# A change to a kernel

A Trainium2 kernel in raw Bass. Each change is traced through the code before it is run; then its result is given, and at the end why.

## The inputs

From the reference program:

~~~python
D_MODEL = 1024
BATCH = 1
SEQ = 512
DEPTH = 1
N_META = 16
D_MIX = 2 * D_MODEL
D_SSD = D_MIX // 2
SSD_HEAD_DIM = 64
SSD_HEADS = D_SSD // SSD_HEAD_DIM
SSD_GROUPS = 2
SSD_HEADS_PER_GROUP = SSD_HEADS // SSD_GROUPS
SSD_STATE = 128
SSD_CONV = 4
SSD_CHUNK = 256
D_XBC = D_SSD + 2 * SSD_GROUPS * SSD_STATE
D_S5 = D_MIX - D_SSD
S5_GROUP_WIDTH = 16
S5_GROUPS = D_S5 // S5_GROUP_WIDTH
S5_STATE = 64
D_FF = 4 * D_MODEL
D_IN_PROJ = D_SSD + D_XBC + SSD_HEADS + D_S5
NORM_EPS = 1e-5
DT_MIN = 0.001
DT_MAX = 0.1
_first_inputs = first_inputs
_narrow_inputs = first_inputs
DEPTH_2 = 2
CTX_LEN = 256
GRID_W = 64
CONV_DIM = 512
CONV_K = 31
NA_HEADS = 8
HEAD_DIM = 64
NA_DIM = NA_HEADS * HEAD_DIM
NA_KH_MAX = 8
NA_KW = 16
ROPE_THETA = 10000.0
FFN_DIM = 2816
FFN_CONV_K = 3
N_BRANCH = 2
EPS = 1e-6
GLU_END = 2 * CONV_DIM
QKV_END = GLU_END + 3 * NA_DIM
IN_DIM = QKV_END + N_BRANCH * D_MODEL
_drawn_inputs = setup_inputs
def setup_inputs(seed=0):
    out = dict(first_inputs(seed))
    for name, value in second_inputs(seed + 1).items():
        if name != "x":
            out[name + "_2"] = value
    return out
def setup_inputs(seed=0):
    import zlib
    import numpy as np
    out = dict(_drawn_inputs(seed))
    spreads = {}
    factors = {'lam_re': 6.675,
     'ctx_2': 2.748,
     'norm1_g_2': 8.0,
     'conv_dw_b_2': 8.0,
     'conv_ln_g_2': 8.0,
     'conv_ln_b_2': 8.0,
     'na_rpb_2': 8.0,
     'norm2_g_2': 6.392,
     'ffn_dw_b_2': 6.896,
     'final_norm_g_2': 2.837}
    for name, (base, spread) in spreads.items():
        noise = np.random.default_rng([zlib.crc32(name.encode()), seed]).standard_normal(out[name].shape)
        drawn = base * np.exp(spread * noise) if base else spread * noise
        out[name] = jnp.asarray(drawn.astype(out[name].dtype))
    for name, factor in factors.items():
        out[name] = (out[name] * factor).astype(out[name].dtype)
    return out
~~~

## The kernel

This version passes the check below. Parts that the changes do not touch are left out, as marked.

~~~python
import itertools
import math
import numpy as np
import concourse.bass as bass
import concourse.mybir as mybir
from concourse.alu_op_type import AluOpType as ALU
F32 = mybir.dt.float32
F32R = mybir.dt.float32r
ACT = mybir.ActivationFunctionType
AX = mybir.AxisListType
P = 128
DM = 1024
NT = DM // P
SEQ, N_META = 512, 16
# ... lines 15 to 18 left out
CHUNK = 128
NCH = 5
FRONT = NCH * CHUNK - TM
# ... lines 22 to 41 left out
R = 4
# ... lines 43 to 59 left out
def vec_layout():
    at = 0
    for name, n in ([("g_mix", 8), ("cw0", 12), ("cw1", 12), ("cw2", 12), ("cw3", 12), ("cb", 12),
                     ("dtb", 1), ("alog", 1), ("dskip", 8), ("g_ssd", 8), ("b_glu", 16), ("g_s5", 8),
                     ("g_mlp", 8), ("g_final", 8), ("gf2", 8), ("c", 16), ("eps5", 1), ("eps6", 1), ("halfpi", 1), ("one", 1)]
                    + [(f"{n}{l}", k) for l in range(2) for n, k in
                       (("bada", 48), ("n1", 8), ("n2", 8), ("dw", 4 * KTAP), ("dwb", 4), ("lng", 4), ("lnb", 4),
                        ("fw0", 44), ("fw1", 44), ("fw2", 44), ("fb", 44))]):
        VEC[name] = (at, n)
# ... lines 69 to 76 stand in the diff
        self.first, self.taken = first, 0
    def part(self, passes):
        s = Steps(self.sem, self.names, self.taken)
        self.taken += passes
# ... lines 81 to 83 left out
    def past(self, step, i=0, back=0):
        return (i + (self.first + CREDIT - back)) * self.n + self.names.index(step) + 1
def build(nc, A, out, ud, yd, pd):
    base, K = 16640, 1024
    def at(name, shape, offset, dt=F32):
        assert base + offset + int(np.prod(shape[1:])) * 4 <= 229368, name
        return nc.alloc_sbuf_tensor_at(name, shape, dt, offset=base + offset, align_bytes=4)
    def sem(name):
        return nc.alloc_semaphore(name)
# ... lines 93 to 110 left out
    O_HH = O_X + 2 * XB
    O_HL = O_HH + 16 * K
# ... lines 113 to 115 left out
    O_C = O_HL + 16 * K
    cst = at("cst", [P, NCONST], O_C)
    O_V = O_C + NCONST * 4
    vec = at("vec", [P, NVEC], O_V)
# ... lines 120 to 126 left out
    SC = O_KC + 8 * K
    SA = SC + (-SC) % 512
    ps = nc.alloc_psum_tensor("ps", [P, 8, 512], F32)
    ident = cst[:, CONST["ident"]:CONST["ident"] + P]
# ... lines 131 to 137 stand in the diff
    def col(name, k=0):
        return vec[:, bass.ds(VEC[name][0] + k, 1)]
    def colr(name, n, k=0):
        return vec[:, VEC[name][0] + k:VEC[name][0] + k + n]
# ... lines 142 to 144 left out
    unit_done = [sem(f"unit_done{s}") for s in range(R)]
    acc_free = [sem(f"acc_free{s}") for s in range(R)]
    ada_landed = [sem(f"ada_landed{s}") for s in range(RA)]
# ... lines 148 to 153 stand in the diff
        return g % R, g // R + i * rb
    def raw_round(g, i=0, rb=0):
        return slot(g, i, rb)[1]
# ... lines 157 to 176 left out
    def split_hi(act, g, i=0, rb=0):
        if g >= N_UNITS or whole(g):
            return
        s, rnd = slot(g, i, rb)
        act.wait_ge(landed[s], (raw_round(g, i, rb) + 1) * 16)
        act.wait_ge(unit_done[s], rnd + 1)
        act.activation(whi[:, s], wraw[:, s], ACT.Copy).then_inc(hi_done[s], 1)
# ... lines 184 to 189 left out
    def pool_units(pool, U, n, per=4):
# ... lines 191 to 194 left out
    def act_units(act, U, n, per=4):
        def body(i):
            for j in range(per):
                split_hi(act, U + j + R, i, per // R)
# ... lines 199 to 209 left out
    def pe_unit(pe, g, i, rb, xh, xl, T, nk=8, dual=False, wide=False, c0=0, more=None, half=None):
# ... lines 211 to 213 left out
        def product(w, x, kt, start, stop):
# ... lines 215 to 217 left out
            if more:
                last = second(pe, s, w, more[x is xl], kt, start, stop)
# ... lines 220 to 238 left out
    def pe_quad(pe, g, i, rb, xh, xl, T, nk=8, hi=None, lo=None, wide=False, c0=0, more=None, between=None, held=None, early=None):
        tail = nk - 2
        def product(j, w, x, kt, start=False, stop=False):
# ... lines 242 to 244 left out
            if more:
                last = second(pe, s, w, more[x is xl], kt, start, stop)
            return last
        if whole(g):
            for kt in range(tail):
                if hi is not None:
# ... lines 251 to 258 left out
            for j in range(R):
                for kt in range(tail, nk):
                    if j == 0 and hi is not None:
# ... lines 262 to 268 left out
        for kt in range(tail):
# ... lines 270 to 272 left out
            if hi is not None:
# ... lines 274 to 278 left out
            if lo is not None:
# ... lines 280 to 296 left out
        for j in range(R):
            product(j, wlo, xh, tail - 1)
            for kt in range(tail, nk):
                if j == 0 and hi is not None:
# ... lines 301 to 303 left out
                if j == 0 and lo is not None:
# ... lines 305 to 308 left out
    def read_out(g, i=0, rb=0, back=0):
        return slot(g, i, rb)[1] + 2 - back
# ... lines 311 to 343 left out
    def norm_act(act, n, T, eps, split=True, shift=None, dst=None, sums=6, one=False):
        norm_root_act(act, n, T, eps, sums)
        if split:
            for kt in range(NT):
# ... lines 348 to 356 stand in the diff
                split_hi(act, R - 1)
    def root_ahead(act):
        act.activation(ahead[:, 0:1], col("eps6"), ACT.Sqrt)
    def norm_root_act(act, n, T, eps, sums=6):
        act.wait_ge(n_sum.sem, n_sum.past("sum", n))
        tail = T % P
        if sums is None:
            ins = act.activation(nst[:, 0, 0:R], ps[:, R:2 * R, 0:1].rearrange("p a b -> p (a b)"), ACT.Sqrt, bias=col(eps))
        elif T > P:
            ins = act.activation(nst[:, 0, 0:T // P], ps[:, sums, 0:T // P], ACT.Sqrt, bias=col(eps))
        if tail:
            ins = act.activation(nst[0:tail, 0, T // P:T // P + 1], ps[0:tail, 6, T // P:T // P + 1], ACT.Sqrt, bias=col(eps)[0:tail])
# ... lines 369 to 371 left out
    def norm_hi_act(act, n, kt, T, shift=None, dst=None, one=False):
# ... lines 373 to 385 left out
    def keep_busy(pe, bank, n):
        for _ in range(n):
            pe.matmul(ps[:, bank, 0:2 * P], ident, cst[:, 0:2 * P], start=True, stop=True)
# ... lines 389 to 391 left out
    def norm_last_sums_pe(pe, n, T):
        pe.wait_ge(n_acc.sem, n_acc.past("acc", squares(n) + NT - 2))
        for j, w in token_tiles(T):
            pe.matmul(ps[0:w, R + j, 0:1], nacc[:, j * P:j * P + w], ones[:, 0:1], start=True, stop=False)
        pe.wait_ge(n_sq.sem, n_sq.past("sq", squares(n) + NT - 1))
        for j, w in token_tiles(T):
            last = pe.matmul(ps[0:w, R + j, 0:1], nsq[:, (NT - 1) % 2, j * P:j * P + w], ones[:, 0:1], start=False, stop=True)
        last.then_inc(n_sum.sem, 1)
    def norm_sums_pe(pe, n, T, bank=6):
        pe.wait_ge(n_acc.sem, n_acc.past("acc", squares(n) + NT - 1))
        for j, w in token_tiles(T):
            last = pe.matmul(ps[0:w, bank, j:j + 1], nacc[:, j * P:j * P + w], ones[:, 0:1], start=True, stop=True)
        last.then_inc(n_sum.sem, 1)
    def norm_rows_pe(pe, n, T):
        pe.wait_ge(n_rec.sem, n_rec.past("rec", n))
        for j, w in token_tiles(T):
            for lo, hi in [(j * P, j * P + w)] if T <= 512 or j != 2 else [(256, 264), (264, 384)]:
                bank, at0 = (7, 0) if T <= 512 else (6, 0) if lo < HALF else (7, HALF)
                last = pe.matmul(ps[:, bank, lo - at0:hi - at0], nst[0:w, 1, j:j + 1].to_broadcast([w, P]),
                                 ident[0:w, lo - j * P:hi - j * P], start=True, stop=True)
        last.then_inc(n_row.sem, 1)
    def norm_dve(dve, n, src, T, gain, split=True, shift=None, dst=None, one=False):
# ... lines 414 to 434 left out
    def norm_scale_dve(dve, n, src, T, gain, shift=None, dst=None, one=False, also=None):
# ... lines 436 to 462 left out
    hi_before, lo_before, t_before, done, kept_lo, scaled_done = [], [], [], 0, 0, 0
    for name in NORM:
        t_before.append(scaled_done)
        scaled_done += 0 if "final" in name or name in RAW else NT
        hi_before.append(done)
        lo_before.append(kept_lo)
        done += 0 if "final" in name else NT
# ... lines 470 to 480 left out
    xbc = at("xbc", [P, XBC_TILES, NCH * CHUNK], SC + 4 * NT * TM)
    ad = at("ad", [16, 2, NCH * CHUNK], TB)
    sp1 = at("sp1", [16, 2], TB + 6144)
    adt = at("adt", [P, NCH, 2, 16], TB + 6208)
    nad = at("nad", [P, NCH, 16], TB + 6848)
    dte = at("dte", [P, NCH, 16], TB + 7168)
    dca = at("dca", [P, NCH, 16], TB + 7488)
# ... lines 488 to 503 left out
    def proj_act(act):
        for m in range(NT):
# ... lines 506 to 511 left out
            split_hi(act, U_U + m + R)
            act.wait_ge(acc_free[s], read_out(U_U + m))
# ... lines 514 to 518 left out
        split_hi(act, U_DT + R)
# ... lines 520 to 527 left out
        for m in range(XBC_TILES):
# ... lines 529 to 534 left out
            split_hi(act, U_XBC + m + R)
# ... lines 536 to 538 left out
        for m in range(NT):
# ... lines 540 to 542 left out
            if m < R:
                split_hi(act, U_Z + m + R)
    def proj_dve(dve):
# ... lines 546 to 561 left out
        dve.tensor_tensor_scan(ad[:, 0], keep, ad[:, 0], 0.0, ALU.mult, ALU.add).then_inc(s_dtd.sem, 1)
        for m in range(XBC_TILES):
            j = m % 4
            dve.wait_ge(acc_free[(U_XBC + m) % R], read_out(U_XBC + m))
# ... lines 566 to 575 left out
    ar = at("ar", [P, 512], O_C + 4 * CONST["keep"])
# ... lines 577 to 604 left out
    def ada_turn(pe, a):
        pe.wait_ge(f_r.sem, f_r.past("rows", a))
        pe.wait_ge(f_r.sem, f_r.past("ada", a, 1))
        pick = ident.rearrange("p (a b) -> p a b", a=4)[:, :, 0:2]
# ... lines 609 to 630 left out
    cbm = at("cbm", [P, 2, CHUNK], XS + 9216)
    st = at("st", [P, 2, 16, HEAD], XS + 10240)
    ce = at("ce", [P, 16, CHUNK], XS + 18432)
    eb = at("eb", [P, 16, CHUNK], XS + 26624)
    assert XS + 26624 == O_HH + K
    wd = at("wd", [P, 2, 16, CHUNK], O_H)
# ... lines 637 to 646 left out
    def chunk(c):
        return slice(c * CHUNK, (c + 1) * CHUNK)
# ... lines 649 to 652 left out
    def ssd_prologue_pe(pe):
        all_freed(pe, U_OUT1)
        pe.wait_ge(s_dtd.sem, s_dtd.past("dt"))
        for c in range(NCH):
            for k in range(2):
                pe.transpose(ps[:, 3, 64 + 32 * c + 16 * k:80 + 32 * c + 16 * k], ad[:, k, chunk(c)], ident[0:16, 0:16])
            end = (c + 1) * CHUNK - 1
            last = pe.matmul(ps[:, 3, 256 + 16 * c:272 + 16 * c], ad[:, 0, end:end + 1].to_broadcast([16, P]), ident[0:16, 0:16], start=True, stop=True)
        last.then_inc(d_pro.sem, 1)
    def ssd_turn_pe(pe, c):
        pe.wait_ge(s_xbc.sem, s_xbc.past("x", XBC_TILES - 1))
        pe.wait_ge(d_sv.sem, d_sv.past("sv", c, 1))
        for m in range(8):
            last = pe.transpose(ps[:, m // 4, (m % 4) * P:(m % 4 + 1) * P], xbc[:, m, chunk(c)], ident)
# ... lines 667 to 764 left out
    def ssd_act(act):
        act.wait_ge(d_scal.sem, d_scal.past("scal"))
        act.activation(dte[:, :], dte[:, :], ACT.Exp)
        act.activation(dca[:, :], ps[:, 3, 256:256 + 16 * NCH].rearrange("p (c h) -> p c h", c=NCH), ACT.Exp).then_inc(d_exps.sem, 1)
# ... lines 769 to 791 left out
    def ssd_pool(pool):
# ... lines 793 to 797 left out
        for c in range(1, NCH):
# ... lines 799 to 804 left out
            if c == NCH - 1:
                pool.wait_ge(d_wm.sem, d_wm.past("wm", 2 * (NCH - 1) - 1))
# ... lines 807 to 816 left out
    def ssd_clamp_dve(dve, c, q):
        dve.wait_ge(d_bc.sem, d_bc.past("bc", 4 * (c - 1) + q))
        dve.tensor_tensor(wd[:, c % 2, heads_of(q)], ps[:, 4 + q % 2].rearrange("p (h l) -> p h l", h=4),
                          adt[:, c, 0, heads_of(q)].unsqueeze(2).to_broadcast([P, 4, CHUNK]), ALU.min).then_inc(d_min.sem, 1)
# ... lines 821 to 826 left out
    def ssd_x_dve(dve, c):
        dve.wait_ge(d_xt.sem, d_xt.past("xt", c))
        last = dve.tensor_tensor(xdt[:, :], ps[:, 0:2].rearrange("p a (h d) -> p (a h) d", d=HEAD),
                                 adt[:, c, 1].unsqueeze(2).to_broadcast([P, 16, HEAD]), ALU.mult)
        if c:
            dve.wait_ge(d_tb.sem, d_tb.past("tb", c))
            dve.tensor_tensor(cbm[:, :], ps[:, 2, 256:512].rearrange("p (a b) -> p a b", a=2),
                              tri.unsqueeze(1).to_broadcast([P, 2, CHUNK]), ALU.mult).then_inc(d_cb.sem, 1)
# ... lines 835 to 849 left out
    def ssd_dve(dve):
# ... lines 851 to 859 left out
        for c in range(1, NCH):
# ... lines 861 to 873 left out
            for g in range(2):
                dve.wait_ge(d_w.sem, d_w.past("w", 2 * (c - 1) + g))
                w = wd[:, c % 2, group(g)]
                dve.tensor_tensor(w, w, cbm[:, g].unsqueeze(1).to_broadcast([P, 8, CHUNK]), ALU.mult).then_inc(d_wm.sem, 1)
# ... lines 878 to 890 left out
    def add_pe(pe, U, n, xh, xl, T, nk=8, hi=None, lo=None, more=None):
        pe_quad(pe, U, 0, 0, xh, xl, T, nk, hi=hi, lo=lo, more=more)
        loop(pe, n - 1, lambda i: [pe_unit(pe, U + R + j, i, 1, xh, xl, T, nk, more=more) for j in range(4)])
    def add_unit_dve(dve, g, i, rb, m, dst, T, gate=None, other=None, r=None):
# ... lines 895 to 908 left out
    def add_dve(dve, U, n, dst, T, gate=None, other=None):
        loop(dve, n, lambda i: [add_unit_dve(dve, U + j, i, 1, i * 4 + j, dst, T, gate, other) for j in range(4)])
        dve.drain()
    def add_norm_dve(dve, U, n, dst, T, gate=None):
# ... lines 913 to 918 left out
    def add_norm_act(act, U, n, src, T):
        added = lambda e, kt: e.wait_ge(acc_free[(U + kt) % R], read_out(U + kt))
# ... lines 921 to 980 left out
    LR, LI, LS, X1, X8, TH, NN, RR, CN, SN, MG, M8, DEN, AM, CR, CI, Q1, Q2 = range(18)
    E8 = 18
    def q(k):
        return pm[:, k]
# ... lines 985 to 994 left out
    def s5_exp_act(act):
        act.wait_ge(s_5in, 16)
        act.activation(q(LS), q(LS), ACT.Exp).then_inc(e_pa.sem, 1)
        act.wait_ge(e_pv.sem, e_pv.past("ls"))
        act.activation(q(MG), q(X1), ACT.Exp)
        act.activation(m8, q(X1), ACT.Exp, scale=8.0).then_inc(e_pa.sem, 1)
# ... lines 1001 to 1009 left out
    def s5_param_dve(dve):
# ... lines 1011 to 1015 left out
        dve.tensor_tensor(q(TH), q(LI), q(LS), ALU.mult).then_inc(e_pv.sem, 1)
# ... lines 1017 to 1028 left out
    def s5_powers_dve(dve):
        dve.wait_ge(e_pa.sem, e_pa.past("sin"))
# ... lines 1031 to 1081 left out
    def s5_load(sp, i):
        if i >= 3:
            sp.wait_ge(f_y.sem, f_y.past("y", i - 3))
        for k in range(LB):
            sp.dma_start(u3[i % 3][16 * k:16 * k + 16], ud[i].rearrange("(g h) (k c) -> k h g c", g=8, k=LB)[k]).then_inc(s_u3[i % 3], 16)
# ... lines 1087 to 1188 left out
    def s5_w_pe(pe, i):
        pe.wait_ge(f_a.sem, f_a.past("bat", i))
        pe.wait_ge(f_v.sem, f_v.past("rot", i, 1))
# ... lines 1192 to 1198 left out
    def s5_y_pe(pe, i, between):
        n = NBW - 1
        pe.wait_ge(f_v.sem, f_v.past("sp", i))
# ... lines 1202 to 1276 left out
    def s5_act(act):
# ... lines 1278 to 1282 left out
        for i in range(NT):
            if i == NT - 1:
                split_hi(act, U_GLU + 2)
# ... lines 1286 to 1298 left out
            elif i == NT - 1:
                split_hi(act, U_GLU + R - 1)
            if i:
                s5_hi(act, i - 1)
            if i == NT - 2:
                for g in range(U_GLU, U_GLU + 2):
                    split_hi(act, g)
# ... lines 1306 to 1312 left out
    def glu_act(act):
        act.wait_ge(f_l.sem, f_l.past("lo", NT - 1))
        n = NORM["s5"]
        out_done = lambda e, kt: e.wait_ge(acc_free[(U_GLU + 2 * kt) % R], read_out(U_GLU + 2 * kt))
        src = lambda kt: s5o[:, kt]
        for m in range(NT):
            g = U_GLU + 2 * m
            split_hi(act, g + R)
            s, rnd = slot(g + 1)
            act.wait_ge(unit_done[s], rnd + 2)
            act.wait_ge(acc_free[g % R], read_out(g, 0, 0, 1))
            act.activation(sgl[:, m % 2], ps[:, s, :], ACT.Sigmoid, bias=col("b_glu", m + 8)).then_inc(acc_free[s], 1)
            split_hi(act, g + 1 + R)
# ... lines 1326 to 1333 left out
    def glu_dve(dve):
        n, src = NORM["s5"], lambda kt: s5o[:, kt]
        for m in range(NT):
# ... lines 1337 to 1339 left out
            dve.wait_ge(acc_free[(g + 1) % R], read_out(g + 1))
# ... lines 1341 to 1350 left out
    def out2_act(act):
        n = NORM["mlp"]
        added = lambda e, kt: e.wait_ge(acc_free[(U_OUT2 + kt) % R], read_out(U_OUT2 + kt))
        for m in range(NT):
            split_hi(act, U_OUT2 + m + R)
# ... lines 1356 to 1376 left out
    def raw_pe(pe, U, n, xh, xl, sums, late=None):
        pe_quad(pe, U, 0, 0, xh, xl, SEQ, early=sums, between=lambda: norm_rows_pe(pe, NORM[n], SEQ), **normed(n))
# ... lines 1379 to 1385 left out
    def raw_sums_ssd(pe):
        for c in range(1, NCH):
# ... lines 1388 to 1394 left out
        def chunk(c, b, last=False):
# ... lines 1396 to 1410 left out
    def mlp_act(act, context):
        act.dma_start(resc[:, :], A["ctxT"]).then_inc(s_c, 16)
        first = NORM["c0a"]
        def chunk(c):
            for m in range(8):
                act.wait_ge(acc_free[(U_FF + m) % R], read_out(U_FF + m, c, 4))
                act.wait_ge(m_l.sem, m_l.past("lo", c * 8 + m, 2))
                act.activation(rv[:, m % 2], rl[:, m % 2], ACT.Square).then_inc(m_v.sem, 1)
                split_hi(act, U_FF + m + R, c, 4)
                act.wait_ge(m_v.sem, m_v.past("v", c * 8 + m))
                act.activation(hhi[:, m], rv[:, m % 2], ACT.Copy).then_inc(m_h.sem, 1)
                for kt in (2 * m, 2 * m + 1) if c is LAST and m < 4 else ():
                    norm_square(act, first, kt, context.src, CTX, lambda e, kt: e.wait_ge(s_c, 16))
            if c is not LAST:
                for m in range(8):
                    split_hi(act, U_FF + 8 + m + R, c, 4)
# ... lines 1427 to 1429 left out
        for m in range(R):
            split_hi(act, N_B1 - 8 + m + R)
        for kt in range(NT):
            norm_hi_act(act, first, kt, CTX, context.modv(0), one=True)
        for m in range(NT):
            norm_square(act, NORM["final1"], m, lambda kt: res[:, kt], SEQ,
                        lambda e, kt: e.wait_ge(acc_free[(N_B1 - 8 + kt) % R], read_out(N_B1 - 8 + kt)))
        norm_root_act(act, NORM["final1"], SEQ, "eps5")
    def mlp_dve(dve, context):
# ... lines 1439 to 1445 left out
        def chunk(c):
            scaled(c, 0)
            for m in range(8):
# ... lines 1449 to 1454 left out
                for kt in (2 * m, 2 * m + 1) if c is LAST and m < 4 else ():
                    norm_add(dve, first, kt, CTX)
            if c is not LAST:
# ... lines 1458 to 1476 left out
    raw = at("raw", [P, 2, SEQ], O_HH + 12 * K)
    vraw = at("vraw", [P, SEQ], O_HL + 14 * K)
    biasb = at("biasb", [P, 4, 2, 2 * P], SA + 40 * K + 512)
    ct = at("ct", [P, SEQ], O_C + 4 * CONST["keep"])
    sm = at("sm", [P, 3, 4], SA + 48 * K + 512)
    lst = at("lst", [P, 2, 4], SA + 48 * K + 576)
    ahead = at("ahead", [P, 1], SA + 48 * K + 608)
# ... lines 1484 to 1509 left out
    class Pass:
        def __init__(self, key, layer, lat, U):
            self.key, self.l, self.lat, self.U = key, layer, lat, U
            self.T = SEQ if lat else CTX
# ... lines 1514 to 1516 left out
            self.res = res if lat else resc
            self.ci = 0 if lat else 1
            full = self.U != U_KV
            nj = 4 if lat else 2
            self.nj, self.W, self.nb = nj, SEQ if lat else CTX, 4 if lat else 2
            self.N = 4 * nj
            def s(name, *names, passes):
                if name not in shared:
# ... lines 1525 to 1531 stand in the diff
            self.c_r = s("conv_reciprocal", "rec", passes=1)
            self.c_n, self.c_h, self.c_lo = s("conv_scaled", "n", passes=4), s("conv_hi", "hi", passes=4), s("conv_lo", "lo", passes=4 * two)
            self.c_g = s("conv_taps", "conv", passes=self.taps - 1)
# ... lines 1535 to 1539 left out
            n_ffn = FF2_TILES if lat else 0
# ... lines 1541 to 1565 left out
    def context_values_pe(pe, p):
        for j in range(4):
            pe.wait_ge(acc_free[(p.U + 4 + j) % R], read_out(p.U + 4 + j))
            for b in range(2):
                last = pe.transpose(ps[:, 4 + j // 2, (2 * (j % 2) + b) * P:(2 * (j % 2) + b + 1) * P], gv[:, j, b * P:(b + 1) * P], ident)
            if j % 2:
                last.then_inc(p.v_p.sem, 1)
    def kv_act(act, p, then):
# ... lines 1574 to 1576 left out
        for j in range(4):
# ... lines 1578 to 1582 left out
            split_hi(act, p.U + j + R)
        for j in range(4):
# ... lines 1585 to 1588 left out
            split_hi(act, g + R)
# ... lines 1590 to 1597 left out
    def context_values_dve(dve, p):
        for a in range(2):
            dve.wait_ge(p.v_p.sem, p.v_p.past("t", a))
            v = ps[:, 4 + a].rearrange("p (j b d) -> p b j d", j=2, b=2)
# ... lines 1602 to 1607 stand in the diff
        return [p.U + 12 + per * n + j for j in range(per)]
    def kind(p, g):
        d = g - p.U
        return ("gate", d - GATE0) if d >= GATE0 else ("qkv"[(d - 8) % 3], (d - 8) // 3)
    def post_of(p, g):
        k, h = kind(p, g)
        if k == "gate" or k != "v" and not p.lat:
            return None
        return 3 * h + "qkv".index(k) if p.lat else h
    def pe_filler(pe, p, g):
# ... lines 1618 to 1620 left out
        pe.wait_ge(acc_free[(g - 2) % R], read_out(g - 2))
# ... lines 1622 to 1629 left out
            pe.matmul(o, whi[:, s, kt], xal[:, kt, 0:p.T], start=False, stop=False)
        lo_split(pe, g, 0, 0)
        for kt in range(NT):
            last = pe.matmul(o, wlo[:, s, kt], xah[:, kt, 0:p.T], start=False, stop=kt == NT - 1)
# ... lines 1634 to 1649 stand in the diff
            pe.wait_ge(p.x_v.sem, p.x_v.past("done", 3 * h + 1))
        else:
            for g in (p.U + 8 + 3 * h, p.U + 9 + 3 * h):
                pe.wait_ge(acc_free[g % R], read_out(g))
    def scores_pe(pe, p, n):
# ... lines 1655 to 1659 left out
        for part in range(2 if p.lat else 1):
            for h in range(2):
                d = slice(64 * h, 64 * h + 64)
                qq = qT[d, j * P:(j + 1) * P]
                if p.lat and part == 0:
# ... lines 1665 to 1669 left out
    def turn_pe(pe, p, n):
# ... lines 1671 to 1674 left out
        for h in range(2):
            for b in range(p.nb):
                last = pe.transpose(ps[:, 6 + h, b * P:(b + 1) * P], pex[:, h, b * P:(b + 1) * P], ident)
        last.then_inc(p.a_turn.sem, 1)
    def values_pe(pe, p, n):
# ... lines 1680 to 1682 left out
        if j == 0:
            pe.wait_ge(p.x_v.sem, p.x_v.past("done", 3 * hp + 2 if p.lat else hp))
# ... lines 1685 to 1688 left out
        for b in range(p.nb):
            for h in range(2):
                if p.lat and b < 2:
                    v = vT[:, WIN_AT[j] + b, 64 * h:64 * h + 64]
                else:
                    v = vctx[:, b - 2 if p.lat else b, hp * P + 64 * h:hp * P + 64 * h + 64]
# ... lines 1695 to 1742 left out
    def evac_act(act, p, g):
        s, rnd = slot(g)
        k, h = kind(p, g)
# ... lines 1746 to 1751 left out
        elif k == "v":
            if h:
                act.wait_ge(p.x_v.sem, p.x_v.past("done", 3 * h - 1 if p.lat else h - 1))
            act.activation(bycol(vraw[:, 0:p.T]) if p.lat else vraw[:, 0:p.T], grid(a) if p.lat else a, ACT.Copy).then_inc(acc_free[s], 1)
        elif p.lat:
            i = "qk".index(k)
            if h:
                act.wait_ge(p.x_v.sem, p.x_v.past("done", 3 * (h - 1) + i))
            act.activation(raw[:, i], a, ACT.Copy, scale=DH ** -0.5 if k == "q" else 1.0).then_inc(acc_free[s], 1)
# ... lines 1761 to 1763 left out
        split_hi(act, g + R)
# ... lines 1765 to 1768 left out
    def exps_act(act, p, n):
        hp, j = divmod(n, p.nj)
        act.wait_ge(p.a_max.sem, p.a_max.past("max", n))
        if p.lat and hp < 3:
            act.dma_start(biasb[:, j], A["attn_bias"][p.l, hp + 1][:, :, j]).then_inc(s_bias[j], 16)
# ... lines 1774 to 1785 left out
    def out_hi_act(act, p, hp):
        src, o = ps[:, 2, 0:p.T], whole_of(p, hhi)[:, 4 + hp, 0:p.T]
        act.wait_ge(p.a_pv.sem, p.a_pv.past("values", hp * p.nj + p.nj - 1))
        act.activation(grid(o) if p.lat else o, bycol(src) if p.lat else src, ACT.Copy).then_inc(p.o_a.sem, 1)
# ... lines 1790 to 1792 left out
    def mix_act(act, p):
        T = p.T
        for m in range(4):
            g = p.U + 2 * m
            split_hi(act, g + R)
            s, rnd = slot(g + 1)
            act.wait_ge(unit_done[s], rnd + 2)
            act.wait_ge(acc_free[g % R], read_out(g, 0, 0, 1))
            act.activation(gs[:, m % 2, 0:T], ps[:, s, 0:T], ACT.Sigmoid).then_inc(acc_free[s], 1)
            split_hi(act, g + 1 + R)
        if p.lat:
            for j in range(4):
                act.dma_start(biasb[:, j], A["attn_bias"][p.l, 0][:, :, j]).then_inc(s_bias[j], 16)
        act.wait_ge(acc_free[(p.U + 6) % R], read_out(p.U + 6))
# ... lines 1807 to 1809 left out
        for n in range(p.N + 2):
# ... lines 1811 to 1821 left out
            if out_due(p, n) is not None:
# ... lines 1823 to 1831 left out
        root_ahead(act)
# ... lines 1833 to 1836 left out
        act.activation(lst[:, 0, 0:T // P], ps[:, (p.U + 3) % R, 0:T // P], ACT.Sqrt, bias=col("eps6")).then_inc(p.c_a.sem, 1)
# ... lines 1838 to 1841 left out
                continue
            act.activation(cn[:, m, 0:T], lsq[:, m, 0:T], ACT.Silu, bias=colr(f"lnb{p.l}", 1, m))
            act.drain()
            act.activation(hhi[:, m, 0:T], cn[:, m, 0:T], ACT.Copy).then_inc(p.c_h.sem, 1)
# ... lines 1846 to 1853 stand in the diff
                dve.tensor_copy(vT[:, 4:6], v[:, 2:4])
                for m_, (lo, hi) in MIX.items():
                    dve.tensor_copy(vT[0:64, m_], v[0:64, lo - 2])
                    ins = dve.tensor_copy(vT[64:P, m_], v[64:P, hi])
# ... lines 1858 to 1866 stand in the diff
                ins = dve.tensor_tensor(bycol(qT[:, :]), grid(x), grid(t), ALU.add)
            else:
                def keys(at, c, n):
                    o = kT[:, at:at + GH * n].rearrange("p (c r) -> p c r", r=GH)
# ... lines 1871 to 1876 left out
        ins.then_inc(p.x_v.sem, 1)
        dve.drain()
    def top_dve(dve, p, n):
        hp, j = divmod(n, p.nj)
        dve.wait_ge(p.a_s.sem, p.a_s.past("scores", n))
        if p.lat:
# ... lines 1883 to 1892 left out
    def out_lo_dve(dve, p, hp):
        src, o, h = ps[:, 2, 0:p.T], hlo[:, 4 + hp, 0:p.T], hhi[:, 4 + hp, 0:p.T].bitcast(F32)
        dve.wait_ge(p.o_a.sem, p.o_a.past("hi", hp))
        if p.lat:
# ... lines 1897 to 1904 left out
    def mix_dve(dve, p):
        T, l = p.T, p.l
        dve.memset(ub[:, :, 0:PADT], 0.0)
        dve.memset(ub[:, :, PADT + T:2 * PADT + T], 0.0)
        for m in range(4):
# ... lines 1910 to 1912 left out
            dve.wait_ge(acc_free[(g + 1) % R], read_out(g + 1))
# ... lines 1914 to 1925 left out
        if p.lat:
            post_dve(dve, p, 0)
            post_dve(dve, p, 1)
        post_at = {n: n + 2 for n in range(10)} if p.lat else {0: 0, 2: 1, 3: 2, 5: 3}
        for n in range(p.N + 2):
            if n < p.N:
# ... lines 1932 to 1934 left out
                elif p.lat:
                    some(1)
                scale_dve(dve, p, n)
            if out_due(p, n) is not None and not p.one:
                out_lo_dve(dve, p, out_due(p, n))
            if n < p.N:
                some(1 if p.lat else 2)
# ... lines 1942 to 1969 left out
    def conv_mean_pe(pe, p):
        pe.wait_ge(p.c_v.sem, p.c_v.past("acc"))
        pe.matmul(ps[:, (p.U + 3) % R, 0:p.T], ones512, lmu[:, 0:p.T], start=True, stop=True).then_inc(p.c_p.sem, 1)
    def conv_var_pe(pe, p):
        pe.wait_ge(p.c_v.sem, p.c_v.past("t"))
        for j in range(p.T // P):
            last = pe.matmul(ps[:, (p.U + 3) % R, j:j + 1], lmu[:, j * P:(j + 1) * P], ones512[:, 0:1], start=True, stop=True)
        last.then_inc(p.c_p.sem, 1)
    def conv_row_pe(pe, p):
        pe.wait_ge(p.c_r.sem, p.c_r.past("rec"))
        for j in range(p.T // P):
            last = pe.matmul(ps[:, (p.U + 3) % R, j * P:(j + 1) * P], lst[:, 1, j:j + 1].to_broadcast([P, P]), ident, start=True, stop=True)
        last.then_inc(p.c_p.sem, 1)
    def mix_pool(pool, p):
        T, l = p.T, p.l
        for g in range(p.U, p.U + 8):
            split_lo(pool, g + R)
        pool.wait_ge(acc_free[(p.U + 6) % R], read_out(p.U + 6))
# ... lines 1988 to 2002 left out
    def merge_pe(pe, p):
# ... lines 2004 to 2025 left out
        pe.wait_ge(acc_free[(M + 3) % R], read_out(M - 1))
# ... lines 2027 to 2091 left out
    def merge_act(act, p, then=None):
# ... lines 2093 to 2096 left out
        split_hi(act, p.U + 36 + R)
        for m in range(NT):
            if m + 1 < NT:
                split_hi(act, p.U + 37 + m + R)
# ... lines 2101 to 2103 left out
        T = p.T
# ... lines 2105 to 2126 left out
        U = p.U + 52
# ... lines 2128 to 2131 left out
        for U, D, t0, n in ffn_units(p):
# ... lines 2133 to 2166 left out
        pe_quad(pe, D, 0, 0, h2hi, h2lo, T, nk, more=(hi, lo), **ready)
# ... lines 2168 to 2173 left out
    def last_down_act(act, D):
        c1 = passes[2]
        n = c1.norm(0)
        root_ahead(act)
        for j in range(R):
            split_hi(act, D + j + R)
        def added(e, kt):
            if kt < R:
                e.wait_ge(acc_free[(D + kt) % R], read_out(D + kt))
# ... lines 2183 to 2186 left out
        split_hi(act, U_KV)
        norm_root_act(act, n, CTX, "eps6")
        for kt in range(NT):
            norm_hi_act(act, n, kt, CTX, c1.modv(0), (xkhi, xklo))
            if kt == 3:
                split_hi(act, U_KV + 1)
        split_hi(act, U_KV + 2)
        split_hi(act, U_KV + 3)
# ... lines 2195 to 2219 left out
        U = p.U + 52
# ... lines 2221 to 2227 left out
    def out_latent_act(act, p, q):
# ... lines 2229 to 2231 left out
        for m in range(R):
            split_hi(act, p.U + 44 + m + R)
        for kt in range(NT):
            norm_hi_act(act, q.norm(1), kt, q.T, q.modv(3), (xchi, xclo))
        added = lambda e, kt: e.wait_ge(acc_free[(p.U + 44 + kt) % R], read_out(p.U + 44 + kt))
        for m in range(NT):
            if m >= R:
                split_hi(act, p.U + 44 + m + R)
# ... lines 2240 to 2254 left out
    def ffn_act(act, p, q):
        T, l = p.T, p.l
        W = T + CTX if q else T
        f, gated, h = (f2, g2, h2hi) if q else (fa, fs[:, :, 1], hhi)
        for U, D, t0, n in ffn_units(p):
# ... lines 2260 to 2262 left out
            for m in range(n):
                t, j = t0 + m, m % 2
                for k, name in enumerate("ag"):
# ... lines 2266 to 2275 left out
                    split_hi(act, g + R)
                act.wait_ge(acc_free[(U + 2 * m + 1) % R], read_out(U + 2 * m + 1))
# ... lines 2278 to 2284 left out
            elif p.after is None or t0 + n < FF2_TILES:
# ... lines 2286 to 2288 left out
    def ffn_dve(dve, p, q):
        T, l = p.T, p.l
        W = T + CTX if q else T
        f, gated, h, hl = (f2, g2, h2hi, h2lo) if q else (fa, fs[:, :, 1], hhi, hlo)
        for U, D, t0, n in ffn_units(p):
# ... lines 2294 to 2320 left out
            elif p.after is None or t0 + n < FF2_TILES:
# ... lines 2322 to 2324 left out
    passes = [Pass("c0", 0, False, N_B1), Pass("l0", 0, True, N_B1 + N_WHOLE),
              Pass("c1", 1, False, U_KV), Pass("l1", 1, True, U_KV + 8)]
# ... lines 2327 to 2329 left out
    SUMS = {"c0b": lambda e, kt: e.wait_ge(acc_free[(N_B1 + N_WHOLE - 8 + kt) % R], read_out(N_B1 + N_WHOLE - 8 + kt)),
            "c1a": lambda e, kt: e.wait_ge(acc_free[(U_KV - 8 + kt) % R], read_out(U_KV - 8 + kt)),
            "l1a": lambda e, kt: e.wait_ge(acc_free[(U_KV - 8 + kt) % R], read_out(U_KV - 8 + kt))}
    def out_context_act(act, p, then):
# ... lines 2334 to 2337 left out
        for m in range(R, NT):
            split_hi(act, p.U + 44 + m + R)
# ... lines 2340 to 2345 left out
        norm_scale_dve(dve, n, then.src, then.T, then.gain(0), then.modv(0), also=lambda kt: add(R + kt // 2) if kt % 2 else None)
# ... lines 2347 to 2361 left out
    with nc.Block() as block:
        @block.sync
        def _(sp):
            sp.dma_start(pm[:, 0:3], A["s5_lam"]).then_inc(s_5in, 16)
            for h in range(4):
                sp.dma_start(xin[:, 2 * h:2 * h + 2], A["x0T"][:, 2 * h:2 * h + 2]).then_inc(s_in[h], 16)
            def load(g, row, i=0, rb=0):
                s = g % R
                if whole(g - R):
                    sp.wait_ge(unit_done[s], slot(g, i, rb)[1] + 1)
                elif g >= R:
                    sp.wait_ge(lo_done[s], freed_round(g, i, rb))
                sp.dma_start(wraw[:, s], A["stream"][row]).then_inc(landed[s], 16)
            def segment(g, row, n):
# ... lines 2376 to 2382 stand in the diff
            sp.dma_start(cst[:, 256:], A["consts"][:, 256:]).then_inc(s_more, 16)
            segment(R, R, U_OUT1 - R)
            sp.wait_ge(e_pv.sem, e_pv.past("kept"))
            sp.wait_ge(e_pa.sem, e_pa.past("mag"))
            sp.dma_start(pd, kept[:, :]).then_inc(s_kept, 16)
            segment(U_OUT1, U_OUT1, R)
            def unit_worked(sp, g):
                s, rnd = slot(g)
                sp.wait_ge(unit_done[s], rnd + 2)
            def load_ada(u):
                s, rnd = ada_slot(u)
                if u == ADA_SSD:
                    sp.wait_ge(ada_used, ADA_SSD)
                if u < RA:
                    unit_worked(sp, U_Z + R + (s - U_Z) % R)
                elif u < ADA_SSD or u >= ADA_SSD + RA:
                    sp.wait_ge(ada_used, u - RA + 1)
                else:
                    unit_worked(sp, U_OUT1 + R + (s - U_OUT1) % R)
                sp.dma_start(wada[:, s], A["w_ada"][u]).then_inc(ada_landed[s], 16)
# ... lines 2403 to 2405 left out
            sp.wait_ge(s_kept, 16)
            sp.wait_ge(n_lo.sem, n_lo.past("lo", 2 * NT - 1))
            sp.wait_ge(d_sq.sem, d_sq.past("sq", NCH - 2))
            sp.dma_start(ks[:, :], pd).then_inc(s_back, 16)
            sp.dma_start(cc5[:, :], A["s5_bc"][:, 2:4]).then_inc(s_5c, 16)
            sp.wait_ge(n_sum.sem, n_sum.past("sum", NORM["ssd"]))
            sp.dma_start(d5[:, :], A["s5_d"]).then_inc(s_5c, 16)
            for b in range(2):
                sp.wait_ge(s_uw[b], 16 * (NT // 2))
            for i in range(2):
                s5_load(sp, i)
            for i in range(NT):
# ... lines 2418 to 2420 left out
                if i + 2 < NT:
                    s5_load(sp, i + 2)
# ... lines 2423 to 2426 left out
            s5_y_out(sp, NT - 1)
            s5_y_back(sp, NT - 1)
# ... lines 2429 to 2435 left out
            segment(U_KV + 8, N_B1 + N_LAYER, N_LAYER)
            for kt in range(0, NT, 2):
                sp.wait_ge(n_fin.sem, n_fin.past("fin", NT + kt + 1))
                sp.dma_start(out[:, kt:kt + 2], res[:, kt:kt + 2]).then_inc(s_out, 16)
# ... lines 2440 to 2446 stand in the diff
            norm_rows_pe(pe, NORM["mix"], TM)
            keep_busy(pe, 5, 3)
            proj_pe(pe)
# ... lines 2450 to 2481 left out
            norm_last_sums_pe(pe, NORM["final2"], SEQ)
            norm_rows_pe(pe, NORM["final2"], SEQ)
        @block.scalar
# ... lines 2485 to 2494 stand in the diff
            proj_act(act)
            ssd_act(act)
            act.dma_start(res[:, :], A["x0T"][:, :, N_META:]).then_inc(s_x, 16)
# ... lines 2498 to 2518 left out
            norm_act(act, NORM["final2"], SEQ, "eps6", split=False, sums=None)
        @block.vector
        def _(dve):
# ... lines 2522 to 2528 stand in the diff
            dve.wait_ge(s_x, 16)
            s5_begin_dve(dve)
            norm_rec_dve(dve, NORM["ssd"], SEQ)
# ... lines 2532 to 2565 left out
        def _(pool):
# ... lines 2567 to 2585 left out
            for p in passes:
                if p.key == "c1":
                    pool_units(pool, p.U, 2)
                else:
# ... lines 2590 to 2593 left out
                    else:
                        pool_units(pool, p.U + 36, 20 if p is passes[-1] else 21)
def consts():
    c = np.zeros((P, NCONST), np.float32)
    i = np.arange(P)
    c[:, CONST["ident"]:][:, :P] = np.eye(P)
# ... lines 2600 to 2619 stand in the diff
    k, m = w.shape
    return w.reshape(k // P, P, m // P, P).transpose(2, 1, 0, 3)
def rows_of_512(w):
    n, k, m = w.shape
    w = w.reshape(n, k // P, P, m // 2048, 4, 512).transpose(0, 3, 1, 4, 2, 5)
    return w.reshape(-1, 2, P, 512).transpose(0, 2, 1, 3).reshape(-1, P, 8, P)
def unit_stream(a):
    units = []
    def add(w):
        w = w.reshape(P, -1)
        if w.shape[1] < 8 * P:
            w = np.concatenate([w, np.zeros((P, 8 * P - w.shape[1]), w.dtype)], 1)
# ... lines 2632 to 2634 left out
    dt = np.concatenate([w[:, o_dt:o_dt + 16], np.zeros((DM, P - 16), w.dtype)], 1)
# ... lines 2636 to 2653 left out
    for l in range(2):
# ... lines 2655 to 2664 left out
        for m in range(NT):
            add(np.concatenate([co[m], na[m]], 1))
# ... lines 2667 to 2675 left out
    return np.stack(units).reshape(-1, P, 8, P)
def packed_vectors(a):
    v = np.zeros((P, NVEC), np.float32)
    def put(name, x):
        o, n = VEC[name]
        v[:, o:o + n] = np.asarray(x).reshape(n, P).T
    def pad(x):
        return np.concatenate([x, np.zeros(P - len(x), x.dtype)])
# ... lines 2684 to 2689 left out
    put("dskip", np.repeat(a["d_ssd"][0], HEAD))
    put("g_final", a["g_final"])
    put("gf2", a["final_norm_g_2"])
    v[:, VEC["c"][0]:][:, :16] = np.stack([a["c_2"][0].reshape(8, P), a["c_ctx_2"].reshape(8, P)], 1).reshape(16, P).T
# ... lines 2694 to 2709 left out
def window_bias(rpb):
    tile0 = [np.arange(16 * t, 16 * t + 16) for t in range(4)]
    stored = [tile0[0], tile0[1], None, None, tile0[2], tile0[3]]
    for m, (lo, hi) in MIX.items():
        stored[m] = np.concatenate([stored[lo][:8], stored[hi][8:]])
    rows = np.arange(GH)
    b = np.full((2, NH, 4, P, 2 * P), NEG, np.float32)
    for j in range(4):
        qc, qr = np.repeat(tile0[j], GH), np.tile(rows, 16)
        kc = np.concatenate([stored[WIN_AT[j]], stored[WIN_AT[j] + 1]])
        kc, kr = np.repeat(kc, GH), np.tile(rows, 32)
        start = np.clip(qc - 8, 0, GW - 16)
        inside = (kc[None] >= start[:, None]) & (kc[None] < start[:, None] + 16)
        dr = kr[None] - qr[:, None] + 7
        dc = np.where(inside, kc[None] - qc[:, None] + 15, 0)
        b[:, :, j] = np.where(inside, rpb[:, :, dr, dc], np.float32(NEG))
    return b.reshape(2, 4, 2, 4, P, 2 * P).transpose(0, 1, 4, 2, 3, 5)
def arrays_of(a):
    a = {k: np.asarray(v) for k, v in a.items()}
    h0 = np.concatenate([a["meta_tokens"], a["x"][0]], 0)
    fm = lambda x: x.T.reshape(-1, P, x.shape[0]).transpose(1, 0, 2)
    pair = lambda x: x.reshape(NPAIR, P).T
    lam = np.stack([pair(a["lam_re"][0]), pair(a["lam_im"][0]), pair(np.repeat(a["log_step"][0], S5_P))], 1)
    b = [a[k][0].reshape(NPAIR, P, S5_H).transpose(1, 0, 2) for k in ("b_re", "b_im")]
    c = [a[k][0].transpose(0, 2, 1).reshape(NPAIR, P, S5_H).transpose(1, 0, 2) for k in ("c_re", "c_im")]
    out = {
        "x0T": fm(h0), "ctxT": fm(a["ctx_2"][0]), "vecs": packed_vectors(a), "consts": consts(),
        "stream": unit_stream(a), "w_ada": rows_of_512(a["w_ada_2"]),
        "attn_bias": window_bias(a["na_rpb_2"]), "s5_lam": lam, "s5_bc": np.stack(b + c, 1), "s5_d": a["d_s5"][0].T,
    }
    return {k: np.ascontiguousarray(v) for k, v in out.items()}
def kernel(**inputs):
# ... lines 2742 to 2745 left out
    A = {k: nc.dram_tensor(k, v.shape, F32, kind="ExternalInput").ap() for k, v in arrays.items()}
    out = nc.dram_tensor("outT", (P, NT, SEQ), F32, kind="ExternalOutput").ap()
    ud = nc.dram_tensor("s5_u", (NT, P, TM), F32, kind="Internal").ap()
    yd = nc.dram_tensor("s5_y", (2, P, SEQ), F32, kind="Internal").ap()
    pd = nc.dram_tensor("s5_p", (P, S5_KEPT), F32, kind="Internal").ap()
    build(nc, A, out, ud, yd, pd)
    r = run_bass_kernel_spmd(nc, [arrays], core_ids=[0])
    got = r.results[0]["outT"]
    return np.ascontiguousarray(got.transpose(2, 1, 0)).reshape(1, SEQ, DM)
~~~

## The check

Each version is built for the chip and then run in the instruction-level simulator with its race detector on. The run must end, and the outputs must be finite and agree with the reference within bounds. A version can fail by a data race, a semaphore race, a deadlock, NaN or inf, wrong values, a read of memory that it has not written, or a refusal by the build. The simulator fills memory that was never written with NaN and refuses most reads of bytes that still belong to an earlier tile. The race detector takes semaphore waits and drains, with what follows from them, as order. Queue order serves between TensorE's matmuls and transposes, except in the row-tile case below; on another engine it does not order a compute instruction's write after an earlier compute instruction's read, whatever the distance. It also counts as data races, when nothing orders them, two engines on one PSUM bank and 32-partition quadrant, reads included; two matmuls from different row tiles of one tiling mode into one bank and quadrant; and two Pool instructions in which different Q7 cores both read or both write the same 16 partitions, the cores being counted from each operand's start partition. A wait on an engine's compute instruction covers its earlier compute instructions. Most reads of SBUF or PSUM bytes last written under another tensor's name are refused, padding included.

## Change 1, to the kernel above

~~~diff
--- before.py
+++ after.py
@@ -69,8 +69,8 @@
         at += n
     return at
 NVEC = vec_layout()
-CONST = {"ident": 0, "ones": 128, "ones512": 256, "tri": 384, "rot": 512, "cos": 640, "sin": 1152, "keep": 1664}
-NCONST = 1664 + NCH * CHUNK
+CONST = {"ident": 0, "ones": 128, "ones512": 256, "tri": 384, "cos": 512, "sin": 1024, "keep": 1536}
+NCONST = 1536 + NCH * CHUNK
 class Steps:
     def __init__(self, sem, names, first=0):
         self.sem, self.names, self.n = sem, names, len(names)
@@ -131,7 +131,6 @@
     ones = cst[:, CONST["ones"]:CONST["ones"] + P]
     ones512 = cst[:, CONST["ones512"]:CONST["ones512"] + P]
     tri = cst[:, CONST["tri"]:CONST["tri"] + P]
-    rot = cst[:, CONST["rot"]:CONST["rot"] + P]
     cosT = cst[:, CONST["cos"]:CONST["cos"] + SEQ]
     sinT = cst[:, CONST["sin"]:CONST["sin"] + SEQ]
     keep = cst[0:16, CONST["keep"]:CONST["keep"] + NCH * CHUNK]
@@ -148,6 +147,7 @@
     ada_used = sem("ada_used")
     s_in = [sem(f"inputs_landed{h}") for h in range(4)]
     s_cst = sem("const_landed")
+    s_vec = sem("vectors_landed")
     s_more = sem("later_const_landed")
     s_out = sem("out_landed")
     def slot(g, i=0, rb=0):
@@ -348,9 +348,10 @@
                 norm_hi_act(act, n, kt, T, shift, dst, one)
     def norm_first_act(act):
         n = NORM["mix"]
+        for g in range(2):
+            split_hi(act, g)
         norm_root_act(act, n, TM, "eps5")
-        for g in range(R - 1):
-            split_hi(act, g)
+        split_hi(act, 2)
         for kt in range(NT):
             norm_hi_act(act, n, kt, TM)
             if kt == 1:
@@ -1525,7 +1526,7 @@
                     shared[name] = steps(name, *names)
                 return shared[name].part(passes if full or name[:2] == "v_" else 0)
             two = 0 if self.one else 1
-            self.x_p, self.x_v = s("turned_in", "post", passes=12 if lat else 4), s("turned_out", "done", passes=12 if lat else 4)
+            self.x_p, self.x_v = s("turned_in", "post", passes=4), s("turned_out", "done", passes=12 if lat else 4)
             self.v_p, self.v_v = s("v_turned", "t", passes=0 if full else 2), s("v_done", "v", passes=0 if full else 2)
             self.c_v = s("conv_v", "acc", "cen0", "cen1", "cen2", "cen3", "t", passes=1)
             self.c_a, self.c_p = s("conv_a", "sq0", "sq1", "sq2", "sq3", "root", passes=1), s("conv_p", "mu", "var", "row", passes=1)
@@ -1602,6 +1603,7 @@
             dve.tensor_copy(vctx[:, :, 2 * a * P:2 * (a + 1) * P].rearrange("p b (j d) -> p b j d", j=2), v).then_inc(p.v_v.sem, 1)
         dve.drain()
     PRE = 4
+    TURNED = [*range(16, 32), *range(16)]
     GATE0 = 20
     def fillers(p, n):
         per = 16 // p.N
@@ -1634,16 +1636,13 @@
         last.then_inc(unit_done[s], 1)
     def pe_post(pe, p, g):
         i = post_of(p, g)
-        if i is None:
+        k, h = kind(p, g)
+        if k != "v":
             return
-        k, h = kind(p, g)
         pe.wait_ge(acc_free[g % R], read_out(g))
         pe.wait_ge(p.x_v.sem, p.x_v.past("done", i, 1))
-        if k == "v":
-            for b in range(p.T // P):
-                last = pe.transpose(ps[:, 3, b * P:(b + 1) * P], vraw[:, b * P:(b + 1) * P], ident)
-        else:
-            last = pe.matmul(ps[:, 3, :], rot, raw[:, "qk".index(k), :], start=True, stop=True)
+        for b in range(p.T // P):
+            last = pe.transpose(ps[:, 3, b * P:(b + 1) * P], vraw[:, b * P:(b + 1) * P], ident)
         last.then_inc(p.x_p.sem, 1)
     def keys_ready(pe, p, h):
         if p.lat:
@@ -1846,8 +1845,8 @@
     def post_dve(dve, p, i):
         h, k = divmod(i, 3) if p.lat else (i, 2)
         qT, kT, vT = heads[h]
-        dve.wait_ge(p.x_p.sem, p.x_p.past("post", i))
         if k == 2:
+            dve.wait_ge(p.x_p.sem, p.x_p.past("post", h))
             v = ps[:, 3, 0:p.T].rearrange("p (b d) -> p b d", d=P)
             if p.lat:
                 dve.tensor_copy(vT[:, 0:2], v[:, 0:2])
@@ -1858,9 +1857,12 @@
             else:
                 ins = dve.tensor_copy(vctx[:, :, h * P:(h + 1) * P], v)
         else:
-            x = raw[:, k]
+            g = p.U + 8 + 3 * h + k
+            dve.wait_ge(acc_free[g % R], read_out(g))
+            x, t = raw[:, k], ps[:, 3, :]
+            dve.stream_shuffle(t, x, TURNED)
+            dve.drain()
             dve.tensor_tensor(x, x, cosT, ALU.mult)
-            t = ps[:, 3, :]
             dve.tensor_tensor(t, t, sinT, ALU.mult)
             dve.drain()
             if k == 0:
@@ -2376,7 +2378,7 @@
                 loop(sp, n // R, lambda i: [load(g + j, i * R + (row + j), i, 1) for j in range(R)])
                 for j in range(n - n % R, n):
                     load(g + j, row + j)
-            sp.dma_start(vec[:, :], A["vecs"]).then_inc(s_cst, 16)
+            sp.dma_start(vec[:, :], A["vecs"]).then_inc(s_vec, 16)
             for g in range(R):
                 load(g, g)
             sp.dma_start(bin5[:, :], A["s5_bc"][:, 0:2]).then_inc(s_5b, 16)
@@ -2440,7 +2442,7 @@
             sp.wait_ge(s_out, 16 * (NT // 2))
         @block.tensor
         def _(pe):
-            pe.wait_ge(s_cst, 32)
+            pe.wait_ge(s_cst, 16)
             keep_busy(pe, 5, 4)
             norm_sums_pe(pe, NORM["mix"], TM)
             keep_busy(pe, 5, 1)
@@ -2485,10 +2487,10 @@
         def _(act):
             act.dma_start(cst[:, 0:256], A["consts"][:, 0:256]).then_inc(s_cst, 16)
             s5_exp_act(act)
+            act.activation(ahead[:, 0:1], q(MG)[:, 0:1], ACT.Sqrt)
             for kt in range(NT):
                 norm_square(act, NORM["mix"], kt, lambda kt: xin[:, kt], TM, lambda e, kt: e.wait_ge(s_in[kt // 2], 16))
-            act.wait_ge(s_cst, 32)
-            root_ahead(act)
+            act.wait_ge(s_vec, 16)
             norm_first_act(act)
             s5_sin_act(act)
             act.activation(cs[:, :], colr("c", 16).rearrange("p (k c) -> p k c", c=2), ACT.Silu).then_inc(s_cs, 1)
@@ -2522,7 +2524,7 @@
             s5_param_dve(dve)
             for kt in range(NT):
                 norm_add(dve, NORM["mix"], kt, TM)
-            dve.wait_ge(s_cst, 32)
+            dve.wait_ge(s_vec, 16)
             norm_dve(dve, NORM["mix"], lambda kt: xin[:, kt], TM, g1("g_mix"))
             proj_dve(dve)
             ssd_dve(dve)
@@ -2600,20 +2602,13 @@
     c[:, CONST["ones"]:][:, :P] = 1 / DM
     c[:, CONST["ones512"]:][:, :P] = 1 / CONV
     c[:, CONST["tri"]:][:, :P] = i[:, None] <= i[None, :]
-    r = np.zeros((P, P))
-    for m in range(P):
-        if m % 32 < 16:
-            r[m + 16, m] = -1
-        else:
-            r[m - 16, m] = 1
-    c[:, CONST["rot"]:][:, :P] = r
     half = DH // 2
     inv = (np.float32(10000.0) ** (-np.arange(0, half, 2, dtype=np.float32) / half)).astype(np.float32)
     t = np.arange(SEQ)
     pos = np.where((i % DH < half)[:, None], (t // GW)[None], (t % GW)[None]).astype(np.float32)
     ang = (pos * inv[i % 16][:, None]).astype(np.float32)
     c[:, CONST["cos"]:][:, :SEQ] = np.cos(ang)
-    c[:, CONST["sin"]:][:, :SEQ] = np.sin(ang)
+    c[:, CONST["sin"]:][:, :SEQ] = np.where((i % 32 < 16)[:, None], -np.sin(ang), np.sin(ang))
     c[0:16, CONST["keep"]:] = np.arange(NCH * CHUNK) % CHUNK != 0
     return c
 def tiles(w):
~~~

### Trace

1. The hunks, in order.
- `CONST` loses `rot`. tri stays at 384, cos is at 512, sin at 1024, keep at 1536, and `NCONST` drops by 128 columns.
- The `rot` view goes.
- `s_vec` is added.
- `norm_first_act` issues splits 0 and 1 before the root and split 2 after it.
- `x_p` has 4 passes for a latent pass instead of 12.
- `TURNED` is added.
- `pe_post` serves only v units.
- `post_dve` waits on `acc_free` for q and k, and shuffles `raw` into PSUM bank 3.
- The vec DMA signals `s_vec`. PE waits for `s_cst` 16. ACT and DVE wait for `s_vec` 16.
- ACT's early Sqrt reads `q(MG)` instead of `col("eps6")`, and runs earlier.
- The sine table takes the sign.

2. Layout. `O_V = O_C + NCONST * 4` falls by 512 bytes. `SA = SC + (-SC) % 512` keeps its distance from SC, because the shift is exactly 512. `ar` and `ct` need 512 columns from keep, which has 640. `xbc` and `ahead` move together with their neighbours. The DRAM constants take their width from `NCONST`. The two DMAs still split at column 256, so ident and ones come with the first. Space shrinks.

3. Rotation arithmetic. The old matrix gave out[m] = -x[m+16] for m % 32 < 16, else x[m-16]. `TURNED` = 16..31, 0..15 is its own inverse, so the direction of the mask does not matter. Partition 0 receives x[16], partition 16 receives x[0], and partition 40 (8 in its quadrant) receives x[56]. The sine is negative where i % 32 < 16. The product is -x[m+16]·sin, then +x[m-16]·sin, as before. The mask has 32 entries.

4. Legality of the shuffle. Input `raw` is fp32 SBUF and output `ps[:, 3, :]` is fp32, 512 columns, one bank. The Trainium skill's PSUM page lets VectorE write 4-byte dtypes there. The whole bank is written by the shuffle before `tensor_tensor(t, t, sinT)` reads it, with a drain between. The same drain separates the shuffle's read of x from the in-place cosine product.

5. Does raw hold the right unit when DVE reads it? `evac_act` writes `raw[:, i]` and increments `acc_free[s]`. DVE waits `acc_free[g % R] >= read_out(g)` with g = p.U + 8 + 3h + k: p.U+8 and +9 for head 0, p.U+11 and +12 for head 1, p.U+17 and +18 for head 3. ACT overwrites `raw[i]` only after `past("done", 3 * (h - 1) + i)`, which follows the draining of that post's reads. This closes both directions.

6. Bank 3 between PE and DVE. For v of head h, i = 3h+2 and PE waits for done 3h+1, so both DVE posts of that head are over: done 1, 4, 7, 10. DVE's next shuffle (q of head h+1) follows its own v post, which waited for x_p `past("post", h)`, and `post_dve` ends in a drain. Head 3 ends with v, as before.

7. Can the first shuffle of a latent pass meet an earlier user of bank 3? The removed PE matmul used to put this first write on PE's queue. The GLU units p.U..p.U+7 use banks by slot. ACT reads the sigmoid half, and `mix_dve` waits `acc_free[(g + 1) % R]` for all four pairs. The unit p.U+11 would matter if it accumulated in bank 3. `pe_filler` waits for `read_out(g - 2)`, which fits two alternating banks, but the destination line and the issue of the four PRE units are left out. Nothing printed puts them in bank 3.

8. Counts of x_p. It has one step name. c0 produces four v posts with i = h. c1 is KV only and takes 0. l0 and l1 each produce four. `part(passes)` takes 4 each, and DVE waits `past("post", h)` for h = 0..3. In c0, `post_of` returns h and `divmod` is not used, so h is right there too. A gate unit leaves `pe_post` by `k != "v"`.

9. Deadlock? DVE's posts 0 and 1 need ACT evacuations of p.U+8 and +9, in the PRE group. At turn n DVE performs post n+2, unit p.U+10+n, while the fillers of turn n have reached p.U+12+n, so its producer is two turns earlier. PE's wait for done 3h+1 before a v transpose is the old value. No new cycle appears.

10. Start-up semaphores. `s_cst` now receives one increment of 16, and each changed wait asks for 16. PE reads ident and ones only, both covered. ACT reads `col("eps5")` after `s_vec`; DVE reads the gain after `s_vec`. The early Sqrt no longer touches vec. `s5_exp_act` reads no vec. Splits 0 and 1 before the root wait for `landed`, which the SP loads raise without needing the norm.

11. Early Sqrt. ACT writes `q(MG)` with Exp, then writes `m8`, then reads `q(MG)[:, 0:1]`. Is this read-after-write ordered? No semaphore wait or drain stands between. The m8 Exp intervenes. The Trainium skill's VectorE page measures stale reads between consecutive operations, for a ScalarE accumulator too, and says that one intervening DVE operation removes it; for ACT plain outputs it does not say. The check's stated queue rule denies a write after an earlier read, and this is the opposite direction. `mlp_act` does wait on `m_v` before reading its own `rv`. This place stays a residual risk.

12. The other side of that read: a later write to MG would need order. ACT's later `e_pa` sine increment covers it; whether DVE rewrites MG before that is in left-out lines. The value is an exponential, so the root is finite, and `ahead` is not read in the printed lines. Its earlier write stands close to where the old one stood.

13. Weighing. Values, counts and layout close. The riskiest new access is DVE's write to bank 3, closed by `past("done", i, 1)` on PE, `past("post", h)` on DVE, and the GLU waits. The main doubt is ACT's undrained read of `q(MG)`, which could be called a data race; with an instruction between, the forecast is that it passes.

Verdict before the run: it passes the check (chance of passing: 66 in 100).

### Result

The version failed with a data race.

~~~text
RaceCondition: Single-core race (core 0)
READ(pm_99) without proper synchronization with prior op WRITE(pm_99) which is Activation instruction #3, but this READ is only synchronized with Activation instructions through #2.
Prior Instruction I-13475 : ACT Activation wait:S[s5_param_vector]>=13 out=[dt.float32@pm_99_set+320:[[768, 128], [1, 32]]] in=[dt.float32@pm_99_set+96:[[768, 128], [1, 32]], 0, 1, 0] func=ActivationFunctionType.Exp 
Current Instruction I-13477 : ACT Activation out=[dt.float32@ahead_153_set:[[1, 128], [1, 1]]] in=[dt.float32@pm_99_set+320:[[768, 128], [1, 1]], 0, 1, 0] func=ActivationFunctionType.Sqrt 
~~~

## Trying a fix

Step 11 found this: `I-13475` is the Exp into `q(MG)`, ACT instruction #3, and `I-13477` is the early Sqrt reading it, ordered only through #2. An `act.drain()` before the Sqrt supplies the missing order, as `mix_act` does between its Silu and Copy.

~~~diff
--- before.py
+++ after.py
@@ -2488,4 +2488,5 @@
             act.dma_start(cst[:, 0:256], A["consts"][:, 0:256]).then_inc(s_cst, 16)
             s5_exp_act(act)
+            act.drain()
             act.activation(ahead[:, 0:1], q(MG)[:, 0:1], ACT.Sqrt)
             for kt in range(NT):
~~~

The drain completes both Exps before the Sqrt reads `q(MG)`, and it changes no count, wait target or space. The Sqrt stays early. What remains is whatever this fault hid: a rewrite of `q(MG)` by DVE before the sine step, or the new DVE write to PSUM bank 3 meeting an earlier user. Both rest on left-out lines and look unlikely, so a pass is the better bet. Chance of passing: 77 in 100.

The patched version passed the check.

The run confirms that the drain orders the Sqrt behind the Exp into `q(MG)`, and no hidden fault showed; the patched version was not run on a chip. The patch cures the fault and keeps the early Sqrt on its new operand.

## Why change 1 failed

The check's rule decides: outside TensorE, only waits and drains, with what follows from them, order a read after a write. Before the change the Sqrt read `col("eps6")`, DMA data covered by `act.wait_ge(s_cst, 32)`.

Effect on a chip, not run: no printed line reads `ahead`, so a stale value would reach no output on the printed lines. The Trainium skill's VectorE page says that the DRAIN gap after each Vector operation is not a data-visibility fence; that gap is not the explicit `act.drain()` of the patch.

The trace in hindsight. Step 11 reached the exact pair, "Is this read-after-write ordered? No semaphore wait or drain stands between", then left it as a "residual risk". It cited a VectorE finding, that one intervening DVE operation removes the stale read, and left open whether that holds for plain ACT outputs. It also took the check's queue sentence as covering only a write after an earlier read. The check grants queue order to TensorE alone, so the lack of a wait or drain was already the failure.

Step 12 says that the write of `ahead` stands close to the old place, but the eight `norm_square` calls and a wait used to come before it. Step 13 then let "an instruction between" decide the forecast.

To carry over. When a change makes an instruction on an engine other than TensorE read a buffer that the same engine wrote, look for a wait or drain that covers that write; a wait on a later compute instruction of that engine covers it too. An intervening instruction on the same queue does not by itself count as order in this check, even for a dummy operation whose result is not used.
